# A change to a kernel

A Trainium2 kernel in raw Bass. Each change is traced through the code before it is run; then its result is given, and at the end why.

## The inputs

From the reference program:

~~~python
D_MODEL = 1024
BATCH = 1
SEQ = 1024
DEPTH = 1
CHUNK = 64
N_MIXERS = 3
N_HEADS = 16
HEAD_DIM = D_MODEL // N_HEADS
Q_BLOCK = 128
SG_CHUNK = 128
SG_WIDTH = D_MODEL
SG_GROUPS = 8
SG_GROUP_DIM = SG_WIDTH // SG_GROUPS
CONV_WIDTH = 31
D_FF = 4 * D_MODEL
N_A = (DEPTH + 2) // N_MIXERS
N_B = (DEPTH + 1) // N_MIXERS
N_C = DEPTH // N_MIXERS
EPS = 1e-6
D_MIX = D_MODEL
D_POOL = D_MIX // 4
POOL_WINDOWS = (2, 4, 8, 16)
N_POOL_GROUPS = len(POOL_WINDOWS)
POOL_GROUP = D_POOL // N_POOL_GROUPS
D_RWKV = D_MIX - D_POOL
HEAD_SIZE = 64
N_RWKV_HEADS = D_RWKV // HEAD_SIZE
D_DECAY_LORA = 64
D_AAA_LORA = 64
D_GATE_LORA = 128
D_RWKV_IN = 3 * D_RWKV + D_DECAY_LORA + D_AAA_LORA + D_GATE_LORA
D_IN = D_POOL + D_RWKV_IN
N_GROUPS = 4
EXPERTS_PER_GROUP = 8
N_EXPERTS = N_GROUPS * EXPERTS_PER_GROUP
TOP_K = 2
D_EXPERT = D_MODEL // 4
ROW_BLOCK = 128
LN_EPS = 1e-5
LNX_EPS = 64e-5
DEEPNORM_ALPHA = (2.0 * DEPTH) ** 0.25
DEEPNORM_BETA = (8.0 * DEPTH) ** -0.25
def setup_inputs(seed=0):
    out = dict(first_inputs(seed))
    for name, value in second_inputs(seed + 1).items():
        if name != "x":
            out[name + "_2"] = value
    return out
def setup_inputs(seed=0):
    import zlib
    import numpy as np
    out = dict(_drawn_inputs(seed))
    spreads = {}
    factors = {'norm_mix': 4.219,
     'fox_q_norm': 5.695,
     'fox_k_norm': 6.257,
     'a0_2': 4.622,
     'k_k_2': 23.644,
     'k_a_2': 3.193,
     'lnx_b_2': 28.92,
     'ln1_b_2': 3.768,
     'router_group_b_2': 4.998,
     'router_expert_b_2': 7.635,
     'ln2_b_2': 5.52,
     'w_up_2': 4.148,
     'lnx_g_2': 3.401}
    for name, (base, spread) in spreads.items():
        noise = np.random.default_rng([zlib.crc32(name.encode()), seed]).standard_normal(out[name].shape)
        drawn = base * np.exp(spread * noise) if base else spread * noise
        out[name] = __import__('jax').numpy.asarray(drawn.astype(out[name].dtype))
    for name, factor in factors.items():
        out[name] = (out[name] * factor).astype(out[name].dtype)
    return out
~~~

## The kernel

This version passes the check below. Parts that the changes do not touch are left out, as marked.

~~~python
from contextlib import ExitStack
import concourse.bass as bass
from concourse import mybir
F32 = mybir.dt.float32
BF16 = mybir.dt.bfloat16
I32 = mybir.dt.int32
U32 = mybir.dt.uint32
ALU = mybir.AluOpType
ACT = mybir.ActivationFunctionType
AX = mybir.AxisListType
P = 128
S = 1024
# ... lines 13 to 34 left out
    def sem(self, name):
        handle = self.stack.enter_context(self.nc.semaphore(f"{self.tag}_{name}"))
        USED.append(handle)
        return handle
# ... lines 39 to 106 left out
def stage_norm_qkv(nc, x, cols1, w_ada, w_f, b_f, w_qkv, qk_gain, main, xres, modc, cols, silu, hT, wf, fb, ss, f_rows, gates, norm, gain, ident):
# ... lines 108 to 118 left out
    BLOCKS_OF = {"c11": (0, 0), "c22": (1, 1), "c21": (1, 0), "c12": (0, 1)}
    SQUARES = ("c11", "c22", "c21", "c12")
    with Scope(nc, "qkv") as s:
# ... lines 122 to 167 left out
        with nc.Block() as block:
# ... lines 169 to 188 left out
            def _(pe):
                def product(c, i, name):
# ... lines 191 to 197 left out
                    t1, t2 = i * P, NB + i * P
# ... lines 199 to 203 left out
                    weights = {"m1": lambda k: hT[:, k, t1:t1 + P], "m2": lambda k: hT[:, HK + k, t1:t1 + P],
                               "m5": lambda k: S1[k][:, i * P:(i + 1) * P], "m6": lambda k: S2[k][:, i * P:(i + 1) * P],
                               "m7": lambda k: hT[:, k, t2:t2 + P], "m4": lambda k: hT[:, HK + k, t2:t2 + P],
# ... lines 207 to 214 left out
                def turn(r):
# ... lines 216 to 246 left out
                for r in range(KT):
                    turn(r)
# ... lines 249 to 251 left out
                for r in range(KT, 2 * KT):
                    turn(r)
# ... lines 254 to 280 left out
            def _(act):
                def squares(c, i, name):
# ... lines 283 to 286 left out
                    t2, n2 = BLOCKS_OF[name]
                    at = c * QN + n2 * HN
                    nc.scalar.activation(sq, main[:, i + 4 * t2, at:at + HN], ACT.Square).then_inc(squared, 1)
# ... lines 290 to 349 left out
            def _(dve):
# ... lines 351 to 370 left out
                def block_of(c, i, name):
                    t2, n2 = BLOCKS_OF[name]
                    at = c * QN + n2 * HN
                    return main[:, i + 4 * t2, at:at + HN]
# ... lines 375 to 377 left out
                def reduce_squares(c, i, name):
                    t2, n2 = BLOCKS_OF[name]
                    dve.wait_ge(squared, square_at(c, i, name))
                    h = (c * QN + n2 * HN) // HD
                    nc.vector.tensor_reduce(ss[:, i + 4 * t2, h:h + HPB], sq.rearrange("p (h d) -> p h d", d=HD),
# ... lines 383 to 549 left out
def stage_attention(nc, x, xres, qkv, norm, gain, tail, f_rows, w_ada, w_o, silu, ada_acc, ident, ident16, future16):
    first = attention_turns()
    with Scope(nc, "att") as s:
# ... lines 553 to 562 left out
        turn = s.ps("turn", [P, 2, NB])
# ... lines 564 to 578 left out
        with nc.Block() as block:
# ... lines 580 to 603 left out
            def _(pe):
                def turn_qk(p, r):
# ... lines 606 to 610 left out
                    for j in range(4):
                        last = nc.tensor.transpose(turn[:, 0, j * P:(j + 1) * P], qkv[:, 4 * (r % 2) + j, cols(r // 2, p)], ident[:])
# ... lines 613 to 634 left out
                def turn_p(g, c):
                    i = tile_of(g)
                    for h in range(2):
# ... lines 638 to 641 left out
                        for j in range(4 * c, min(4 * c + 4, i + 1)):
                            last = nc.tensor.transpose(turn[:, h, (j % 4) * P:(j % 4 + 1) * P],
# ... lines 644 to 659 left out
                def turn_r(p, half):
                    pe.wait_ge(spread, 2 * p + half + 1)
                    pe.wait_ge(left[0], first["r", p, half])
                    for n in range(4):
                        last = nc.tensor.transpose(turn[:, 0, n * P:(n + 1) * P], rwide[:, half, n, :], ident[:])
# ... lines 665 to 687 left out
            def _(dve):
# ... lines 689 to 705 left out
                def take_p(g, c):
# ... lines 707 to 710 left out
                    nc.vector.tensor_copy(probT[g % 2][:, 1, c * NB:c * NB + w], turn[:, 1, 0:w]).then_inc(left[1], 1)
# ... lines 712 to 755 left out
            def _(act):
                def take_qk(p, r):
                    act.wait_ge(turned[0], first["qk", p, r] + 1)
                    dst = qkv[:, 4 * (r % 2):4 * (r % 2) + 4, cols(r // 2, p)]
                    src = turn[:, 0, :].rearrange("p (a b) -> p a b", b=P)
# ... lines 761 to 764 left out
                def take_p(g, c):
# ... lines 766 to 769 left out
                    nc.scalar.copy(probT[g % 2][:, 0, c * NB:c * NB + w], turn[:, 0, 0:w]).then_inc(left[0], 1)
                def take_r(p, half):
# ... lines 772 to 774 left out
                    nc.scalar.copy(rT, turn[:, 0, :]).then_inc(left[0], 1)
# ... lines 776 to 825 left out
def finish_pass(nc, dve, C, gate, xres, t1, ended, base, copied):
# ... lines 827 to 852 left out
    yield from row(m5, t1 + 1, 1, at22)
# ... lines 854 to 856 left out
    yield from row(m1, t1, 0, at11)
# ... lines 858 to 860 left out
    yield from row(m4, t1 + 1, 0, at21)
# ... lines 862 to 865 left out
    yield from row(m3, t1, 1, at12)
def stage_out_mlp(nc, main, tail, early, w1, w2, w_head, xres, ada_acc, b_ada, cols, modc, gates, ones, ident):
# ... lines 868 to 872 left out
    with Scope(nc, "mlp") as s:
# ... lines 874 to 950 left out
        def last_user(place):
            users = []
            for n in range(2 * FPAIRS):
                users += [(n, name) for name in PRODUCTS]
                if 1 <= n <= 4:
                    users += [("turn", 2 * (n - 1)), ("turn", 2 * (n - 1) + 1)]
# ... lines 957 to 974 left out
        with nc.Block() as block:
# ... lines 976 to 1018 left out
            def _(pe):
# ... lines 1020 to 1024 left out
                def out_product(q, name):
# ... lines 1026 to 1028 left out
                    t1, t2 = 2 * q, 2 * q + 1
# ... lines 1030 to 1033 left out
                    rows, cols_of = {"m1": (main[:, t1, 0:NB], WO11), "m2": (main[:, t1, NB:D], WO21), "m5": (OS1, OT1),
                                     "m6": (OS2, OT2), "m7": (main[:, t2, 0:NB], WO12), "m4": (main[:, t2, NB:D], OT4),
# ... lines 1036 to 1040 left out
                def turn_h(half, c):
# ... lines 1042 to 1047 left out
                    else:
                        b = turn_bank(c)
                        read_before(("turn", c))
# ... lines 1051 to 1053 left out
                def read_before(place):
# ... lines 1055 to 1057 left out
                    if user[0] == "turn":
# ... lines 1059 to 1102 left out
                def down_product(g, j, name):
                    t1, t2 = ((2 * (g % 2) + e) * P for e in range(2))
# ... lines 1105 to 1109 left out
                    lhsT, rhs = {"m1": (raw(0, t1), weight(0, 0)), "m2": (raw(1, t1), weight(1, 0)),
                                 "m3": (S[:, 3 * P:4 * P], weight(1, 1)), "m4": (raw(1, t2), T[2]),
# ... lines 1112 to 1116 left out
                    for need in NEEDS.get(name, ()):
# ... lines 1118 to 1240 left out
            def _(dve):
# ... lines 1242 to 1296 left out
                def down_sums(g, j, i, x):
# ... lines 1298 to 1317 left out
                    else:
                        t1, t2 = ((2 * (g % 2) + e) * P for e in range(2))
                        A11, A12, A21, A22 = (hidden(2 * j + f)[:, t:t + P] for f, t in ((0, t1), (1, t1), (0, t2), (1, t2)))
# ... lines 1321 to 1350 left out
                def out_take(q, name):
# ... lines 1352 to 1357 left out
                    needs = {"u3": "u2", "u4": "u2", "c22": "u3", "c21": "u3", "c12": "u4"}.get(name)
# ... lines 1359 to 1456 left out
LEVELS = 6
# ... lines 1458 to 1461 left out
class Steps:
    def __init__(self, sem, names):
        self.sem, self.names = sem, names.split()
    def at(self, i, name):
        return i * len(self.names) + self.names.index(name) + 1
# ... lines 1467 to 1475 left out
def stage_pool(nc, main, tail, early, head_cols, pool_w, inv_count, lora_in, gate, xres, y_dram, ident, pre, A):
# ... lines 1477 to 1479 left out
    with Scope(nc, "pool") as s:
# ... lines 1481 to 1498 left out
        with nc.Block() as block:
# ... lines 1500 to 1521 left out
            def _(pe):
                def project(half, n):
                    b = place(half, n)
                    if half and b >= 4:
                        pe.wait_ge(x_taken, KT)
                    at = NB * (1 - half)
                    for k in range(KT):
                        last = nc.tensor.matmul(ps[:, b, :], lhsT=ws[:, n, k, :], rhs=xT[:, k, at:at + NB],
                                                start=(k == 0), stop=(k == KT - 1))
                    last.then_inc(mm, 1)
# ... lines 1532 to 1538 left out
                for n in GROUP_ORDER:
                    project(0, n)
# ... lines 1541 to 1547 left out
                for n in GROUP_ORDER:
                    project(1, n)
# ... lines 1550 to 1613 left out
                    nc.vector.scalar_tensor_tensor(out=dif[:, n, lo:(half + 1) * NB], in0=dst[:, PAD + lo:hi],
                                                   scalar=hc[:, 4 + n:5 + n], in1=z[:, n, PAD + lo:hi],
                                                   op0=ALU.mult, op1=ALU.subtract).then_inc(mapped, 1)
                for _ in finish_pass(nc, dve, copies, gate, xres, 6, ended, 0, lambda i: None):
                    pass
                nc.vector.memset(z[:, :, 0:PAD], 0.0).then_inc(cleared, 1)
                nc.vector.memset(acc[:, :, 0:PAD], 0.0).then_inc(cleared, 1)
                dve.wait_ge(ended, 15)
                dve.wait_ge(cleared, 2)
                dve.wait_ge(c_in, 48)
                for half in range(2):
                    for n in LORA:
                        lora_mix(half, n)
                    dve.wait_ge(lora, 2 * half + 2)
                    for n in POOLED:
                        pool_sums(half, n)
                        dve.wait_ge(mapped, 2 * half + POOLED.index(n) + 1)
def stage_rwkv(nc, ps, main, tail, early, pre, w_rkv, lora_up, ln_rows, lora_in, w_mix, ident):
    UT = 2 * P
    UNITS = PAIRS * WPAIRS
    NW = UT // WIN
    HALVES = P // WIN
    MID = WIN // 2 - 1
    TOP = LEVELS - 1
    with Scope(nc, "rwkv") as s:
        ws, up, par_all, gains, cst, head_of, keep = pre.ws, pre.up, pre.par_all, pre.gains, pre.cst, pre.head_of, pre.keep
        xT, mixT = main[:, :, 2 * D:3 * D], main[:, :, 0:D]
        halves = tail[:, 768:768 + UNITS * NPAR]
        rest_ka = tail[:, 1024:1024 + UNITS * NPAR]
        rk_all = tail[:, 1280:1280 + 2 * UNITS].rearrange("p (u h) -> p u h", h=2)
        causal = cst[:, 0:4, :].rearrange("p a b -> p (a b)")
        level = [cst[:, 4 + n, :] for n in range(LEVELS)]
        same_place = cst[:, 4 + LEVELS, :]
        Z = s.sb("Z", [P, 3, UT + 1])
        rkv = s.sb("rkv", [P, 3, UT])
        R, K, V = (rkv[:, n, :] for n in range(3))
        T0, LW, L, LM, SA, AG, RK, KK, SQ, EP, EN, EX = (
            early[:, n * UT:(n + 1) * UT] for n in range(12))
        ends = s.sb("ends", [P, NW + 1])
        fac_log = s.sb("fac_log", [P, NW])
        fac_exp = s.sb("fac_exp", [P, NW])
        fac_in = s.sb("fac_in", [P, NW - 1])
        n2 = s.sb("n2", [P, 2, 2])
        bon = s.sb("bon", [P, 2, 2])
        AR = early[:, 12 * UT:16 * UT].rearrange("p (a b c) -> p a b c", a=2, b=2)
        KB = s.sb("KB", [P, 2, 2, P])
        tm = s.sb("tm", [P, 2, 3, P])
        GM = tail[:, 1536:2560].rearrange("p (h w n c) -> p h w n c", h=2, w=2, n=4)
        TI = tail[:, 0:256].rearrange("p (u c) -> p u c", u=4)
        TX = tail[:, 256:512].rearrange("p (u c) -> p u c", u=4)
        XS = tail[:, 512:768].rearrange("p (u c) -> p u c", u=4)
        AW = tail[:, 2560:3072].rearrange("p (u a c) -> p u a c", u=4, a=2)
        GH = tail[:, 3072:3584].rearrange("p (u a c) -> p u a c", u=4, a=2)
        QT = s.sb("QT", [P, NW, WIN])
        ZT = s.sb("ZT", [P, NW, HS])
        ST = s.sb("ST", [P, NW, HS])
        STF = s.sb("STF", [P, HS])
        Y = s.sb("Y", [P, 2, 2, HS])
        YN = s.sb("YN", [P, 2, 2, HS])
        BV = s.sb("BV", [P, 2, 2, HS])
        stats = s.sb("stats", [P, 4, 6])
        mv = s.sb("mv", [P, 4, 2])
        rstd = s.sb("rstd", [P, 3, 4])
        def mixed(u):
            n = min(u, UNITS - 1)
            return mixT[:, 2 + n // WPAIRS, n % WPAIRS * UT:(n % WPAIRS + 1) * UT]
        w_in = [s.sem("w_in_r"), s.sem("w_in_k"), s.sem("w_in_v")]
# ... lines 1681 to 1692 stand in the diff
        dve_w = Steps(s.sem("dve_win"), "gb0 gb1 gb2 gb3 ab0 ab1 tx0_0 tx0 gk ti0_0 ti0 ti1 tx1_0 tx1_1 tx1 ti2 tx2_0 tx2_1 tx2 bon "
                      "ti3 tx3_0 tx3_1 tx3 ti4 tx4_0 tx4_1 tx4 tx5 "
                      "stf0 q st0 stf1 st1 stf2 st2 stf3 st3")
        pool_w = Steps(s.sem("pool_win"), "bv")
        pe_y = Steps(s.sem("pe_norm"), "back")
        act_y = Steps(s.sem("act_norm"), "y_root n0 n1 n2 n3")
        dve_y = Steps(s.sem("dve_norm"), "s0 s1 s2 s3 a0 a1 a2 a3 y_eps y_inv y_nb y_out")
        pool_y = Steps(s.sem("pool_norm"), "y_g y_bv")
        pool_a = Steps(s.sem("pool_make"), "rk")
        def units():
            return [(2 * h + w, w, h) for h in range(2) for w in range(2)]
        def rows(e):
            return slice(e * WIN, (e + 1) * WIN)
        def heads(h):
            return slice(h * HS, (h + 1) * HS)
        def places():
            return [(i, w, h, e) for i, w, h in units() for e in range(HALVES)]
        def crossed():
            return [(2 * h + w, w, h, e, e ^ h) for w in range(2) for h in range(2) for e in range(HALVES)]
        def quarters(w):
            return [(2 * h + w, h, e) for h in range(2) for e in range(HALVES)]
        def wait(eng, steps, unit, name):
            if not (isinstance(unit, int) and unit < 0):
                eng.wait_ge(steps.sem, steps.at(unit, name))
        def each_unit(eng, body, around_last=None):
            for q in range(-1, UNITS + 1):
                last = q % WPAIRS == WPAIRS - 1
                nxt = q + 1 < UNITS
                if q == UNITS and around_last:
                    around_last(0)
                body(q, 0 if last else (q % WPAIRS + 1) * UT, (q + 1) // WPAIRS if last and nxt else None, q > 0, 0 <= q < UNITS, nxt)
                if q == UNITS and around_last:
                    around_last(1)
        with nc.Block() as block:
            @block.sync
            def _(sp):
                for n in range(2):
                    sp.dma_start(main[:, :, D + n * NB:D + (n + 1) * NB], w_mix[n]).then_inc(mix_in, 16)
                for p in range(1, PAIRS):
                    for n in (1, 0, 2):
                        sp.wait_ge(pe_a.sem, pe_a.at((p - 1) * WPAIRS + WPAIRS - 1, "rkv"[n]))
                        sp.dma_start(ws[:, n, :, :], w_rkv[p][:, n, :, :]).then_inc(w_in[n], 16)
                        if n == 0:
                            sp.wait_ge(pe_a.sem, pe_a.at((p - 1) * WPAIRS + WPAIRS - 1, "g"))
                            sp.dma_start(up[:], lora_up[p]).then_inc(up_in, 16)
                sp.wait_ge(mix_in, 32)
                sp.wait_ge(pe_a.sem, pe_a.at(UNITS - 1, "g"))
                for n in range(2):
                    sp.dma_start(lora_in[:, n, :], ln_rows[n].partition_broadcast(P)).then_inc(rows_in, 16)
                sp.wait_ge(rows_in, 32)
            @block.tensor
            def _(pe):
                A_BANK, B_BANK = 6, 7
                def body(q, col, new_pair, prev, win, nxt):
                    u, y = q + 1, q - 1
                    def columns(k, part):
                        return xT[part, k, (col + NB) % S:(col + NB) % S + UT]
                    def decay_and_rate(unit):
                        if unit >= UNITS:
                            return
                        if unit and unit % WPAIRS == 0:
                            pe.wait_ge(up_in, 16 * (unit // WPAIRS))
                        for n in range(2):
                            last = nc.tensor.matmul(ps[:, 4 + n, 0:UT], lhsT=up[heads(n), n, :],
                                                    rhs=lora_in[heads(n), 0, bass.ds(unit % WPAIRS * UT, UT)], start=True, stop=True)
                        last.then_inc(pe_l.sem, 1)
                    def project_keys():
                        if new_pair:
                            pe.wait_ge(w_in[1], 16 * new_pair)
                        for k in range(KT):
                            last = nc.tensor.matmul(ps[:, B_BANK, 0:UT], lhsT=ws[:, 1, k, :], rhs=columns(k, slice(0, P)),
                                                    start=(k == 0), stop=(k == KT - 1))
                        last.then_inc(pe_a.sem, 1)
                    def project(n, halves):
                        if not nxt:
                            return
                        banks = (A_BANK, 4) if n == 0 else (B_BANK, 1)
                        if 0 in halves:
                            if new_pair:
                                pe.wait_ge(w_in[n], 16 * new_pair)
                            if n == 0:
                                wait(pe, act_a, u, "a")
                            else:
                                wait(pe, act_a, u, "g")
                                if win:
                                    wait(pe, act_w, q, "aw1")
                        for at in halves:
                            k, half = at // 2, at % 2
                            if n and at == 1:
                                wait(pe, dve_a, u, "n2")
                            for m in range(2):
                                last = nc.tensor.matmul(ps[heads(m), banks[half], 0:UT], lhsT=ws[heads(half), n, k, heads(m)],
                                                        rhs=columns(k, heads(half)), start=(k == 0), stop=(k == KT - 1))
                        if 2 * KT - 1 in halves:
                            last.then_inc(pe_a.sem, 1)
                    def gram(w):
                        for n in range(2):
                            at = (2 * w + n) * 2 * WIN
                            for i, h, e in quarters(w):
                                last = nc.tensor.matmul(ps[rows(e), 2 + h, at:at + 2 * WIN].rearrange("p (a b) -> p a b", a=2),
                                                        lhsT=KB[heads(h), w, 1 - n, rows(e)],
                                                        rhs=AR[heads(h), u % 2, :, w * P + e * WIN:w * P + (e + 1) * WIN],
                                                        start=True, stop=True)
                        return last
                    if win:
                        wait(pe, dve_a, q, "R")
                        wait(pe, dve_w, y, "st3")
                        for w in range(2):
                            for n, src in enumerate((AR[:, q % 2, 0, w * P:(w + 1) * P], KB[:, w, 1, :], KB[:, w, 0, :],
                                                     V[:, w * P:(w + 1) * P])):
                                last = nc.tensor.transpose(ps[:, w, n * P:(n + 1) * P], src, ident[:])
                        last.then_inc(pe_w.sem, 1)
                    if nxt:
                        if u < 2:
                            decay_and_rate(u)
                        if new_pair:
                            pe.wait_ge(up_in, 16 * new_pair)
                        wait(pe, act_a, u - 1, "v")
                        wait(pe, act_w, y, "y1")
                        nc.tensor.matmul(ps[:, B_BANK, UT:2 * UT], lhsT=up[:, 2, :], rhs=lora_in[:, 1, bass.ds(col, UT)],
                                         start=True, stop=True).then_inc(pe_a.sem, 1)
                        project_keys()
                    def sums_by_head(at, rows_of, factor):
                        for w in range(2):
                            for h in range(2):
                                for e in range(HALVES):
                                    last = nc.tensor.matmul(ps[rows(e), h, at + w:at + w + 1],
                                                            lhsT=rows_of[heads(h), w * P + e * WIN:w * P + (e + 1) * WIN],
                                                            rhs=factor[heads(h), h:h + 1], start=True, stop=True)
                        return last
                    def between(l):
# ... lines 1824 to 1829 stand in the diff
                                sums_by_head(0, RK, rk_all[:, q, :]).then_inc(pe_w.sem, 1)
# ... lines 1831 to 1839 stand in the diff
                        if l == 5:
                            if prev:
                                if nxt:
                                    wait(pe, dve_a, u, "n2")
                                elif win:
                                    wait(pe, dve_w, q, "bon")
                                wait(pe, pool_y, y, "y_bv")
                                for w in range(2):
                                    last = nc.tensor.transpose(ps[:, 5, w * P:(w + 1) * P], YN[:, w, :, :].rearrange("p h d -> p (h d)"),
                                                               ident[:])
                                last.then_inc(pe_y.sem, 1)
                            project(2, range(11, 13))
                    def behind(l):
                        if l == 1:
                            project(0, range(4, 7))
                        if l == 2:
                            project(0, range(10, 13))
                        if l == 3:
                            project(2, range(1, 4))
                        if l == 4:
                            project(2, range(8, 11))
                    for l in range(1, LEVELS):
                        if win:
                            wait(pe, dve_w, q, f"ti{l - 1}")
                            for i, w, h, e, to in crossed():
                                last = nc.tensor.matmul(ps[rows(to), 2 + h, w * WIN:(w + 1) * WIN], lhsT=GM[rows(e), h, w, 0, :],
                                                        rhs=TI[rows(e), i, :], start=True, stop=True)
                            last.then_inc(pe_w.sem, 1)
                            if l == 1:
                                wait(pe, act_w, q, "b3")
                                wait(pe, dve_w, q, "gk")
                                for i, w, h, e, to in crossed():
                                    last = nc.tensor.matmul(ps[rows(to), h, w * HS:(w + 1) * HS], lhsT=GM[rows(e), h, w, 2, :],
                                                            rhs=tm[rows(e), w, 2, heads(h)], start=True, stop=True)
                                last.then_inc(pe_w.sem, 1)
                        between(l)
                        if win:
                            wait(pe, act_w, q, f"x{l}")
                            if l == 1:
                                wait(pe, act_w, q, "tx_1")
                            else:
                                wait(pe, dve_w, q, f"tx{l - 1}")
                            if l == TOP and nxt:
                                wait(pe, dve_a, u, "r_z")
                            for i, w, h, e, at in crossed():
                                if l < TOP:
                                    last = nc.tensor.matmul(ps[rows(e), 2 + h, w * WIN:(w + 1) * WIN], lhsT=TX[rows(at), i, :],
                                                            rhs=XS[rows(at), i, :], start=True, stop=True)
                                else:
                                    last = nc.tensor.matmul(ps[rows(at), 4, i * WIN:(i + 1) * WIN], lhsT=XS[rows(at), i, :],
                                                            rhs=TX[rows(at), i, :], start=True, stop=True)
                            last.then_inc(pe_w.sem, 1)
                        behind(l)
                    project(2, range(13, 16))
                    if not win:
                        if nxt:
                            wait(pe, dve_a, u, "R")
                            for w in range(2):
                                last = gram(w)
                            last.then_inc(pe_a.sem, 1)
                        return
                    wait(pe, dve_w, q, f"tx{TOP}")
                    wait(pe, act_w, q, "aw1")
                    if prev:
                        wait(pe, dve_y, y, "y_out")
                    elif nxt:
                        wait(pe, dve_a, u, "n2")
                    for tile in range(2):
# ... lines 1908 to 1911 left out
                        last.then_inc(pe_w.sem, 1)
# ... lines 1913 to 1934 left out
                    def e_state(n):
# ... lines 1936 to 1938 left out
                        last.then_inc(pe_w.sem, 1)
# ... lines 1940 to 1944 left out
                    if nxt:
# ... lines 1946 to 1949 left out
                    wait(pe, act_w, q, "gh0")
                    e_from_v(0)
                    wait(pe, act_w, q, "gh1")
# ... lines 1953 to 1956 left out
                    last.then_inc(pe_w.sem, 1)
                    wait(pe, dve_w, q, "bon")
                    if nxt:
# ... lines 1960 to 1965 left out
                    last.then_inc(pe_w.sem, 1)
                    y_from_h(0)
                    e_from_h(0).then_inc(pe_w.sem, 1)
                    wait(pe, act_w, q, "z")
                    wait(pe, dve_w, y, "st3")
                    wait(pe, pe_w, q, "own0")
                    e_state(0)
                    e_from_v(1)
                    e_from_h(1).then_inc(pe_w.sem, 1)
# ... lines 1975 to 1978 left out
                    y_state(1).then_inc(pe_w.sem, 1)
                    if nxt:
                        wait(pe, dve_a, u, "R")
                        gram(0)
                    wait(pe, dve_w, q, "st1")
                    wait(pe, pe_w, q, "own1")
# ... lines 1985 to 1987 left out
                    y_from_h(1).then_inc(pe_w.sem, 1)
# ... lines 1989 to 1991 left out
                    if nxt:
                        gram(1).then_inc(pe_a.sem, 1)
                    wait(pe, pe_w, q, "own2")
                    y_state(2)
                    y_state(3).then_inc(pe_w.sem, 1)
# ... lines 1997 to 2009 left out
            def _(act):
                def body(q, col, new_pair, prev, win, nxt):
                    u, y = q + 1, q - 1
                    def make(*args, **kw):
                        if nxt:
# ... lines 2015 to 2019 left out
                    def x_out(l):
                        if win:
                            wait(act, pe_w, q, f"x{l}")
# ... lines 2023 to 2033 left out
                    if win:
                        wait(act, pe_w, q, "turn")
# ... lines 2036 to 2048 left out
                    if nxt:
                        wait(act, pe_a, u, "k")
                        copy(act_a, Z[:, 1, 1:], bank(7))
                        copy(act_a, mixed(u), ps[:, 7, UT:2 * UT])
                    if win:
                        wait(act, pe_w, q, "ak_v")
                        copy(act_w, AW[:].rearrange("p (h w) a d -> p h w a d", h=2)[:, :, :, 1, :],
                             ps[:, 0:2, 0:2 * HS].rearrange("p h (w d) -> p h w d", w=2))
                    if nxt:
# ... lines 2058 to 2066 left out
                    if nxt:
# ... lines 2068 to 2073 left out
                    if nxt:
                        wait(act, pe_a, u, "r")
# ... lines 2076 to 2083 left out
                    if nxt:
                        wait(act, pe_a, u, "v")
                        copy(act_a, Z[:, 2, 1:], bank(7))
                    if win:
                        for w in range(2):
                            wait(act, pe_w, q, f"gh{w}")
                            copy(act_w, GH[:].rearrange("p (h w) a d -> p h w (a d)", w=2)[:, :, w, :],
                                 ps[:, 4 - 2 * w:6 - 2 * w, 0:P])
                        wait(act, pe_w, q, "z")
                        copy(act_w, ZT[:].rearrange("p (w e) d -> p w e d", e=HALVES),
                             ps[:, 0:HALVES, 0:2 * HS].rearrange("p e (w d) -> p w e d", w=2))
                        for w in range(2):
                            wait(act, pe_w, q, ("y_half", "y")[w])
# ... lines 2097 to 2102 left out
            def _(pool):
                def body(q, col, new_pair, prev, win, nxt):
# ... lines 2105 to 2120 left out
                    if nxt:
# ... lines 2122 to 2125 left out
            def _(dve):
# ... lines 2127 to 2135 left out
                def body(q, col, new_pair, prev, win, nxt):
                    u, y = q + 1, q - 1
                    def make(need, ins_of, *args, **kw):
                        if nxt:
# ... lines 2140 to 2145 left out
                                wait(dve, dve_y, y, need)
                            ins_of(*args, **kw).then_inc(dve_y.sem, 1)
                    def window(need, ins_of, *args, **kw):
                        if win:
                            if need:
                                wait(dve, dve_w, q, need)
                            ins_of(*args, **kw).then_inc(dve_w.sem, 1)
                    def get(steps, unit, name, exists):
                        if exists:
                            wait(dve, steps, unit, name)
                    def t_in(l):
                        if l < TOP:
                            get(pe_w, q, f"t{l}", win)
                            window(None, put, by_head(TI), block_of[l],
                                   ps[:, 2:4, 0:2 * WIN].rearrange("p h (w t) -> p h w t", w=2))
                            window(f"ti{l}", nc.vector.transpose, tail[:, 256:384], tail[:, 0:128])
                            for e in range(2):
                                window(None, nc.vector.transpose, tail[rows(1 - e), 384:512], tail[rows(e), 128:256])
                        else:
                            get(pe_w, q, f"u{l}", win)
                            window(f"tx{l - 1}", put, by_head(TX), block_of[l],
                                   ps[:, 4, 0:4 * WIN].rearrange("p (h w t) -> p h w t", h=2, w=2))
                    def col_of(n, table=par_all):
                        at = min(u, UNITS - 1) * NPAR + n
                        return table[:, at:at + 1]
                    get(pe_a, q, "gram", win)
                    if win:
                        wait(dve, dve_a, q, "n2")
                    for w in range(2):
                        for h in range(2):
                            window(None, stt, out=GM[:, h, w, 0:2, :].rearrange("p a b -> p (a b)"),
                                   in0=ps[:, 2 + h, 4 * w * WIN:(4 * w + 2) * WIN],
                                   scalar=n2[:, w, h:h + 1], in1=causal[:, 0:2 * WIN], op0=ALU.mult, op1=ALU.mult)
                    first = (TX[:, 0:2, :], XS[:, 2:4, :])
                    for h in range(2):
                        window("gb3", tt, first[h], GM[:, h, :, 0, :], level[0].unsqueeze(1).to_broadcast([P, 2, WIN]), ALU.mult)
                    for h in range(2):
                        window(f"ab{h}", tt, first[h], first[h], same_place.unsqueeze(1).to_broadcast([P, 2, WIN]), ALU.add)
                    window(None, tt, GM[:, :, :, 2:4, :].rearrange("p h w a b -> p (h w) (a b)"),
                           ps[:, 2:4, :].rearrange("p h (w a) -> p (h w) a", w=2)[:, :, 2 * WIN:4 * WIN],
                           causal[:, 2 * WIN:4 * WIN].unsqueeze(1).to_broadcast([P, 4, 2 * WIN]), ALU.mult)
                    window("tx0_0", nc.vector.transpose, tail[:, 0:128], tail[:, 256:384])
                    window("tx0", nc.vector.transpose, tail[:, 128:256], tail[:, 640:768])
                    get(act_w, y, "y1", prev)
                    for n in range(4):
                        norm(None, nc.vector.bn_stats, stats[:, n, :], Y[:, n // 2, n % 2, :])
                    for n in range(4):
                        norm("s3" if n == 0 else None, nc.vector.bn_aggr, mv[:, n, :], stats[:, n, :])
                    norm("a3", ts, rstd[:, 0, :], mv[:, :, 1], LNX_EPS, None, ALU.add)
                    get(act_a, u, "a", nxt)
                    make(None, ts, LW[:], LW[:], 0.5 * DECAY, 0.5 * DECAY, ALU.mult, ALU.add)
                    make("lw", nc.vector.tensor_tensor_scan, L[:], keep[:], LW[:], 0.0, ALU.mult, ALU.add)
                    t_in(1)
                    make("scan", tt, windows(LM), windows(L), windows(L)[:, :, MID:MID + 1].to_broadcast([P, NW, WIN]), ALU.subtract)
                    make("lm", tt, EX[:], LM[:], LW[:], ALU.subtract)
                    make("lm", copy, ends[:, 1:NW + 1], windows(LM)[:, :, WIN - 1])
                    make("ends", tt, fac_log[:], ends[:, 0:NW], windows(L)[:, :, MID], ALU.add)
                    make("fac", copy, ends[:, 0:1], ends[:, NW:NW + 1])
                    if new_pair is not None:
                        wait(dve, dve_a, u - 1, "carry")
                        nc.vector.memset(Z[:, :, 0:1], 0.0).then_inc(zeroed, 1)
                        dve.wait_ge(zeroed, new_pair + 1)
                    get(act_a, u, "k", nxt)
                    make(None, tt, T0[:], Z[:, 1, 0:UT], Z[:, 1, 1:], ALU.subtract)
                    get(pool_a, q, "rk", win and nxt)
                    make("k_d", stt, out=K, in0=T0[:], scalar=col_of(MU_K), in1=Z[:, 1, 1:], op0=ALU.mult, op1=ALU.add)
                    t_in(2)
# ... lines 2213 to 2221 stand in the diff
                    get(act_y, y, "y_root", prev)
                    norm(None, rec, rstd[:, 1, :], rstd[:, 1, :])
                    norm("y_inv", stt, out=rstd[:, 2, :], in0=mv[:, :, 0], scalar=-1.0, in1=rstd[:, 1, :], op0=ALU.mult, op1=ALU.mult)
                    t_in(3)
                    get(act_a, u, "r", nxt)
                    make(None, tt, Z[:, 0, 1:], ps[:, 4, 0:UT], Z[:, 0, 1:], ALU.add)
                    make("r_z", tt, T0[:], Z[:, 0, 0:UT], Z[:, 0, 1:], ALU.subtract)
                    t_in(4)
                    make("r_d", stt, out=R, in0=T0[:], scalar=col_of(MU_R), in1=Z[:, 0, 1:], op0=ALU.mult, op1=ALU.add)
                    make(None, stt, out=SA[:], in0=SA[:], scalar=1.0, in1=KK[:], op0=ALU.add, op1=ALU.mult)
                    if prev:
                        gate_then_out = mixed(y)
                        wait(dve, act_a, y, "g")
                        wait(dve, pe_y, y, "back")
                        norm(None, stt, out=gate_then_out, in0=ps[:, 5, 0:UT], scalar=par_all[:, y * NPAR + LNX_B:y * NPAR + LNX_B + 1],
                             in1=gate_then_out, op0=ALU.add, op1=ALU.mult)
                    t_in(5)
                    get(act_a, u, "ex", nxt)
                    get(pe_w, q, "turn", win)
                    make(None, stt, out=AR[:, u % 2, 0, :], in0=KK[:], scalar=-1.0, in1=EX[:], op0=ALU.mult, op1=ALU.mult)
                    make("sakk", tt, KB[:, :, 1, :], tiles(SA), tiles(EN), ALU.mult)
                    make("k_a", tt, KB[:, :, 0, :], K.rearrange("p (w t) -> p w t", w=2), tiles(EN), ALU.mult)
                    get(dve_a, q, "fac_in", win)
                    window(None, ts, STF[:], ST[:, 0, :], fac_in[:, 0:1], None, ALU.mult)
                    get(act_a, u, "v", nxt)
                    make(None, tt, Z[:, 2, 1:], ps[:, 1, 0:UT], Z[:, 2, 1:], ALU.add)
                    make("v_z", tt, T0[:], Z[:, 2, 0:UT], Z[:, 2, 1:], ALU.subtract)
                    make("v_d", stt, out=V, in0=T0[:], scalar=col_of(MU_V), in1=Z[:, 2, 1:], op0=ALU.mult, op1=ALU.add)
                    make("r", tt, AR[:, u % 2, 1, :], R, EP[:], ALU.mult)
                    get(pe_w, q, "q", win)
                    window(None, tt, QT[:].rearrange("p (w e) t -> p w e t", e=HALVES),
                           ps[:, 2:2 + HALVES, 0:2 * WIN].rearrange("p e (w t) -> p w e t", w=2),
                           AR[:, q % 2, 1, :].rearrange("p (w e t) -> p w e t", w=2, e=HALVES), ALU.add)
                    def state_in(n):
                        get(pe_w, q, f"e{n}", win)
                        window(f"stf{n}", stt, out=ST[:, n + 1, :], in0=ps[:, (4, 0)[n // HALVES] + n % HALVES, 0:HS],
                               scalar=fac_in[:, n:n + 1], in1=STF[:], op0=ALU.mult, op1=ALU.add)
                        if n + 1 < NW - 1:
                            window(f"st{n}", ts, STF[:], ST[:, n + 1, :], fac_in[:, n + 1:n + 2], None, ALU.mult)
                    state_in(0)
                    state_in(1)
                    make("v", copy, Z[:, :, 0:1], Z[:, :, UT:UT + 1])
                    state_in(2)
                    if new_pair is not None or not nxt:
                        window("st2", nc.vector.memset, STF[:], 0.0)
                        get(pe_w, q, "e3", win)
                        window(None, nc.vector.memset, ST[:, 0, :], 0.0)
                    else:
                        window("st2", ts, STF[:], ST[:, NW - 1, :], fac_exp[:, 0:1], None, ALU.mult)
                        get(pe_w, q, "e3", win)
                        window("stf3", stt, out=ST[:, 0, :], in0=ps[:, HALVES - 1, 0:HS], scalar=fac_exp[:, 0:1], in1=STF[:],
                               op0=ALU.mult, op1=ALU.add)
                    get(act_a, u, "fac", nxt)
                    make(None, copy, fac_in[:], fac_exp[:, 1:NW])
                nc.vector.memset(ends[:], 0.0).then_inc(cleared, 1)
                nc.vector.memset(ST[:], 0.0).then_inc(cleared, 1)
                ts(halves, par_all[:], 0.5, None, ALU.mult).then_inc(cleared, 1)
                ts(rest_ka, par_all[:], -0.5, 1.0, ALU.mult, ALU.add).then_inc(cleared, 1)
                tt(rk_all, head_of[:].unsqueeze(1).to_broadcast([P, UNITS, 2]),
                   par_all[:].rearrange("p (u n) -> p u n", n=NPAR)[:, :, R_K:R_K + 1].to_broadcast([P, UNITS, 2]),
                   ALU.mult).then_inc(cleared, 1)
                dve.wait_ge(cleared, 5)
                each_unit(dve, body)
                dve.wait_ge(dve_y.sem, dve_y.at(UNITS - 1, "y_out"))
def layer_norm_steps(nc, dve, src, stats, mv, g_row, b_row, n, done, root_ready, rooted):
    for c in range(2):
        done(nc.vector.bn_stats(stats[:, c, :], src[:, c * NB:(c + 1) * NB]))
# ... lines 2289 to 2321 left out
def stage_mix_route(nc, ps, mixT, ws, rows, hres, h_dram, w_router, b_router, counts_in, tok_of_row, routing, w_gu, w_d, gu, dn,
# ... lines 2323 to 2327 left out
    with Scope(nc, "mixr") as s:
# ... lines 2329 to 2338 left out
        both = s.sb("both", [P, TT, EXPERTS])
# ... lines 2340 to 2353 left out
        with nc.Block() as block:
# ... lines 2355 to 2368 left out
            def _(pe):
# ... lines 2370 to 2374 left out
                def turn(t):
# ... lines 2376 to 2411 left out
                for t in range(1, TT):
# ... lines 2413 to 2416 left out
                    turn(t - 1)
# ... lines 2418 to 2425 left out
                turn(TT - 1)
# ... lines 2427 to 2537 left out
def stage_experts_combine(nc, h_dram, w_gu, w_d, gu, dn, xg, over, tok_of_row, routing, y_dram, room, rows, diag, hres, dest, wgt, ln_rows,
# ... lines 2539 to 2541 left out
    with Scope(nc, "ex") as s:
# ... lines 2543 to 2559 left out
        px, pg, ph, py = (ps[:, 2 * n:2 * n + 2, :] for n in range(4))
# ... lines 2561 to 2582 left out
        with nc.Block() as block:
# ... lines 2584 to 2672 left out
            def _(pe):
# ... lines 2674 to 2693 left out
                def p_turn_x(b, n, turn):
                    pe.wait_ge(x_in[n], 16 * turn)
                    pe.wait_ge(pipe.x_taken, b + 1)
                    turn_x(pipe, b, n)
                def p_up(b, n, turn):
                    pe.wait_ge(w_in[n], 32 * turn)
# ... lines 2700 to 2769 left out
            def _(act):
# ... lines 2771 to 2785 left out
                def p_take_y(b, n, turn):
                    act.wait_ge(pipe.downed, b + 3)
                    act.wait_ge(y_out[n % 2], 16 * turn)
# ... lines 2789 to 2826 left out
            def _(dve):
# ... lines 2828 to 2843 left out
                def p_take_y(b, n, turn):
                    dve.wait_ge(pipe.downed, b + 3)
                    dve.wait_ge(y_out[n % 2], 16 * turn)
# ... lines 2847 to 3077 left out
    I = {k: np.asarray(v) for k, v in inputs.items()}
# ... lines 3079 to 3098 left out
~~~

## The check

Each version is built for the chip and then run in the instruction-level simulator with its race detector on. The run must end, and the outputs must be finite and agree with the reference within bounds. A version can fail by a data race, a semaphore race, a deadlock, NaN or inf, wrong values, a read of memory that it has not written, or a refusal by the build. The simulator fills memory that was never written with NaN and refuses most reads of bytes that still belong to an earlier tile.

## Change 1, to the kernel above

~~~diff
--- before.py
+++ after.py
@@ -1681,12 +1681,12 @@
         mixed_first, rows_in = s.sem("mixed_first"), s.sem("rows_in")
         up_in, cleared, zeroed, mix_in = s.sem("up_in"), s.sem("cleared"), s.sem("zeroed"), s.sem("mix_in")
         pe_l = Steps(s.sem("pe_lora"), "wa")
-        pe_a = Steps(s.sem("pe_make"), "g k kk_sum r v gram")
+        pe_a = Steps(s.sem("pe_make"), "g k r kk_sum v gram")
         act_a = Steps(s.sem("act_make"), "w a k g ag kk_sq kk ep en ex fac r v")
         dve_a = Steps(s.sem("dve_make"), "lw scan lm lx ends fac ends_on k_d k k_a sq_max n2 "
                       "r_z r_d r sakk A B K v_z v_d v R carry fac_in")
-        pe_w = Steps(s.sem("pe_win"), "turn x1 ak_v t1 x2 bonus t2 " +
-                     " ".join(f"x{l} t{l}" for l in range(3, TOP)) + f" x{TOP} u{TOP} gh0 gh1 q z own0 "
+        pe_w = Steps(s.sem("pe_win"), "turn x1 ak_v t1 x2 t2 x3 bonus t3 " +
+                     " ".join(f"x{l} t{l}" for l in range(4, TOP)) + f" x{TOP} u{TOP} gh0 gh1 q z own0 "
                      "e0 own1 e1 y_half e2 own2 e3 y")
         act_w = Steps(s.sem("act_win"), "tmkv aw0 aw0_0 aw0_1 b0 b1 b2 b3 tx_0 tx_1 x1 aw1 " + " ".join(f"x{l}" for l in range(2, LEVELS)) +
                       " gh0 gh1 z y0 y1")
@@ -1824,6 +1824,9 @@
                         if l == 1:
                             project(0, range(0, 4))
                         if l == 2:
+                            project(0, range(7, 10))
+                        if l == 3:
+                            project(0, range(13, 16))
                             if win:
                                 wait(pe, act_w, q, "aw1")
                                 wait(pe, pool_a, q, "rk")
@@ -1831,9 +1834,6 @@
                             if nxt:
                                 wait(pe, act_a, u, "kk_sq")
                                 sums_by_head(2, SQ, head_of).then_inc(pe_a.sem, 1)
-                            project(0, range(7, 10))
-                        if l == 3:
-                            project(0, range(13, 16))
                             project(2, range(0, 1))
                         if l == 4:
                             project(2, range(4, 8))
@@ -2213,9 +2213,9 @@
                     get(act_a, u, "kk", nxt)
                     make(None, tt, K, K, AG[:], ALU.mult)
                     get(pe_w, q, "bonus", win)
+                    get(pe_a, u, "kk_sum", nxt)
                     get(pool_w, y, "bv", win and prev)
                     window(None, copy, bon[:].rearrange("p w h -> p h w"), ps[:, 0:2, 0:2])
-                    get(pe_a, u, "kk_sum", nxt)
                     get(act_w, q, "b3", win and nxt)
                     make(None, ts, n2[:].rearrange("p w h -> p h w"), ps[:, 0:2, 2:4], 2.0, 2e-24, ALU.mult, ALU.max)
                     make("sq_max", rec, n2[:].rearrange("p w h -> p (w h)"), n2[:].rearrange("p w h -> p (w h)"))
~~~

### Trace

1. Hunks in order.
 - Names: `pe_a` swaps `r` and `kk_sum`; `pe_w` moves `bonus` from between `x2` and `t2` to between `x3` and `t3`, and the generated part starts at 4.
 - PE `between(2)` keeps only `project(0, range(7, 10))` (banks 6, 4).
 - PE `between(3)` now runs `project(0, range(13, 16))`, the two `sums_by_head` calls (banks 0, 1; columns 0:2 and 2:4), then `project(2, range(0, 1))` (bank 7).
 - DVE: the `kk_sum` wait moves ahead of the `bv` wait and the `bon` copy.

2. Do the `pe_w` names match the increments? LEVELS is 6, TOP is 5. PE issues turn (1), x1 (2), ak_v (3), t1 (4), x2 (5), t2 (6), x3 (7), bonus (8), t3 (9), x4, t4, x5, u5. The string gives `x2 t2 x3 bonus t3`, then x4 t4 from `range(4, TOP)`, then x5 u5. The entry count is unchanged, so later windows keep their bases.

3. Do the `pe_a` names match? KT is 8, so `2 * KT - 1 in halves` fires at half-step 15, in `range(13, 16)`. A unit issues g=1, k=2, r=3, kk_sum=4, v=5, gram=6. For q=-1 there is no bonus, but g, k, r, kk_sum, v and gram still come out in that order. A middle trip q=0 makes unit 1 from base 6: r=9, kk_sum=10. At q=UNITS-1 `nxt` is false: `project` returns and only bonus is issued. At q=UNITS neither is issued. The counts agree.

4. Is every half-step of R still run once, in order? 0–3, 4–6, 7–9, 10–12, 13–15: yes. `start` stays at k=0 and `stop` at k=7 for each half. The sums write banks 0 and 1 only, so their start flags clear no bits of banks 4 and 6; R is also finished by then.

5. Can PE and DVE now wait on each other? DVE runs `t_in(2)`, which waits t2 (6) and gives `ti2` and `tx2`, then waits bonus (8). PE reaches bonus after x3, whose wait is `ti2`, already produced. Bonus also needs `aw1` and pool `rk`; kk_sum needs `kk_sq`. DVE waits for ACT `kk` before bonus, and `kk_sq` precedes it in ACT's names. No wait inside the PE group needs `bon` or `n2` of this trip.

6. The first PE wait on `n2` is `project(2, range(1, 4))` in `behind(3)`, after kk_sum and t3 are issued. DVE produces `n2` before `t_in(3)`, needing bonus, kk_sum, b3 and the previous trip's bv. The circle does not close.

7. Could ACT be the link? PE needs act `x2` for t2 and act `x3` for t3. An ACT wait on bonus or kk_sum ahead of `x_out(2)` would hang it. The ACT lines shown wait on turn, x{l}, k, ak_v, r, v, gh0, gh1, z, y_half and y; several others are left out, so this cannot be closed fully. The r wait is eased, since r no longer follows the sums in PE order. DVE also waits for `y_root` before `t_in(3)`; what ACT does before it is left out.

8. Are banks 0 and 1 free for the sums? `ak_v` is read by the ACT copy that `aw1` covers, and `wait(pe, act_w, q, "aw1")` moved with its matmul. The `turn` copies come no later in ACT's names. Bank 1 is next taken by half 1 of V, held by `wait(pe, dve_a, u, "n2")`. Both DVE reads, `bon` and `n2`, come before that increment; PE's later claims on bank 0 wait on `bon`.

9. Does kk_sum collide with the `bon` read? The skill's PSUM page says a bank × quadrant is shared even at disjoint columns. The copy reads columns 0:2 while kk_sum writes 2:4 of the same banks. The new `get(pe_a, u, "kk_sum", nxt)` stands ahead of the copy, so PE has finished both. With no next unit there is no kk_sum. This ordering is stricter than before.

10. Are `RK` and `SQ` held for longer? They are read one level later. The next RK is for unit u; DVE's `K` write waits pool `rk`, and K does not alias RK. `SQ` has its own slice of `early` and is next written for unit u+1. An overwriter leaning on x3 or r to imply kk_sum could race, but none is visible. Pool's own wait before rewriting RK is left out.

11. The t2 matmul lost its place behind `aw1`. It writes banks 2 and 3 and still waits act `x2`, which follows `aw1` in `act_w` order.

12. Weighing: names, increments and waits moved together. The riskiest access is kk_sum beside the `bon` read, closed by the moved `kk_sum` wait. Residual risk lies in unseen ACT and Pool waits. Forecast: it passes.

Verdict before the run: it passes the check (chance of passing: 88 in 100).

### Result

The version passed the check.

## Why change 1 passed

A near version failed with a data race:

~~~text
PsumBankConflict: PSUM bank conflict (core 0): DVE READ(mixing_ps) and the earlier PE WRITE(mixing_ps) both use PSUM bank 0, partitions 0-31, and nothing orders them: the earlier instruction is PE instruction #4337 and engine DVE is only synchronized with PE instructions through #4332.
Prior Instruction I-13636 :  PE Matmult out=[dt.float32@mixing_ps_set+3:[[4096, 64], [1, 1]]] in=[dt.float32@pre_head_of_set:[[2, 64], [1, 1]], dt.float32@all_early_set+2176:[[4096, 64], [1, 64]]] start_tensor_calc=True stop_tensor_calc=True tile_size=(64, 64) tile_position=(0, 0) 
[cut]
~~~

From that version to this one:

~~~diff
--- before.py
+++ after.py
@@ -2214,7 +2214,7 @@
                     make(None, tt, K, K, AG[:], ALU.mult)
                     get(pe_w, q, "bonus", win)
+                    get(pe_a, u, "kk_sum", nxt)
                     get(pool_w, y, "bv", win and prev)
                     window(None, copy, bon[:].rearrange("p w h -> p h w"), ps[:, 0:2, 0:2])
-                    get(pe_a, u, "kk_sum", nxt)
                     get(act_w, q, "b3", win and nxt)
                     make(None, ts, n2[:].rearrange("p w h -> p h w"), ps[:, 0:2, 2:4], 2.0, 2e-24, ALU.mult, ALU.max)
~~~

The risky place is PSUM bank 0, shared by two small products. `sums_by_head(0, RK, ...)` writes columns 0:2, and `sums_by_head(2, SQ, ...)` writes columns 2:4. The DVE copy to `bon` reads the first pair.

In the earlier kernel both calls preceded the `t2` matmuls on PE, so the `t2` wait in `t_in(2)` already covered kk_sum. Now they come after `t2` and `x3`, and the wait on `bonus` covers only the first call. The line that orders the second is `get(pe_a, u, "kk_sum", nxt)`, now ahead of the copy.

The near version had it after the copy. Its message names a PE write at `mixing_ps_set+3` reading `all_early_set+2176`: SQ starts at 8 × 256 = 2048, plus 128 for w=1, and column 3 is 2 + 1. That is w=1, h=0, e=0, the fifth matmul of the kk_sum call. DVE was synchronized through #4332, and #4337 is five later, so #4332 is the last bonus matmul.

The deciding rule is in the message and the skill's PSUM page: two engines may not use one bank and quadrant at once, even at disjoint columns. No cyclic wait shows in the printed PE and DVE lines, and the run ended.

The trace in hindsight. The decision came in step 9, which names the bank, the columns and the closing wait. One remark there is false: "This ordering is stricter than before". In a window with a next unit, the old `t2` wait in `t_in(2)` already put the copy after kk_sum, since those matmuls preceded `t2` on PE; the moved wait restores that order. Step 11 noted what `t2` lost on the PE side but not this. The recounts hold: bonus is 8, and r and kk_sum are 9 and 10 for unit 1. Steps 7 and 10 rested on left-out ACT and Pool lines, and step 8 on some left-out PE lines; the pass settles these doubts for the simulator only. A chip run is not run.

To carry over. When PE work moves behind a matmul whose semaphore a reader already waits on, check which writes in the reader's PSUM bank that wait covered, other columns included, and find the wait that now covers them before the read.
